# A change to a kernel

A Trainium2 kernel in Tile for eight cores. Each change is traced through the code before it is run; then its result is given, and at the end why.

## The inputs

From the reference program:

~~~python
D_MODEL = 1024
BATCH = 1
SEQ = 512
DEPTH = 2
CHUNK = 64
MIX_WIDTH = D_MODEL
SSM_WIDTH = MIX_WIDTH // 2
SSM_GROUP_CH = 16
SSM_GROUPS = SSM_WIDTH // SSM_GROUP_CH
SSM_STATE = 64
DT_MIN = 1e-3
DT_MAX = 1e-1
ATTN_WIDTH = MIX_WIDTH - SSM_WIDTH
HEAD_DIM = 64
N_HEADS = ATTN_WIDTH // HEAD_DIM
Q_BLOCK = 128
IN_WIDTH = SSM_WIDTH + 3 * ATTN_WIDTH + N_HEADS
PEER_HEADS = 8
PEER_N_KEYS = 128
PEER_EXPERTS = PEER_N_KEYS * PEER_N_KEYS
PEER_TOPK = 16
PEER_QUERY_DIM = 128
PEER_HALF = PEER_QUERY_DIM // 2
PEER_BLOCK = 128
RMS_EPS = 1e-6
kernel_name = "hybrid_s5_fox_peer_trunk"
~~~

The reference program's inputs, by name, type and shape, before any split over the cores:

~~~text
x: bfloat16 [1, 512, 1024]
norm1_g: bfloat16 [2, 1024]
w_in: bfloat16 [2, 1024, 2056]
ssm_lambda_re: bfloat16 [2, 32, 64]
ssm_lambda_im: bfloat16 [2, 32, 64]
ssm_log_dt: bfloat16 [2, 32]
ssm_b_re: bfloat16 [2, 32, 64, 16]
ssm_b_im: bfloat16 [2, 32, 64, 16]
ssm_c_re: bfloat16 [2, 32, 16, 64]
ssm_c_im: bfloat16 [2, 32, 16, 64]
ssm_d: bfloat16 [2, 32, 16]
ssm_w_glu: bfloat16 [2, 512, 512]
ssm_b_glu: bfloat16 [2, 512]
fox_b_f: bfloat16 [2, 8]
g_ssm_out: bfloat16 [2, 512]
g_attn_out: bfloat16 [2, 512]
w_o: bfloat16 [2, 1024, 1024]
norm2_g: bfloat16 [2, 1024]
peer_w_q: bfloat16 [2, 1024, 1024]
peer_keys: bfloat16 [2, 8, 2, 128, 64]
peer_u: bfloat16 [2, 16384, 1024]
peer_v: bfloat16 [2, 16384, 1024]
norm_f: bfloat16 [1024]
~~~

## The kernel

This version passes the check below. Parts that the changes do not touch are left out, as marked.

~~~python
import math
import concourse.bass as bass
from concourse import mybir
F32 = mybir.dt.float32
BF = mybir.dt.bfloat16
U32 = mybir.dt.uint32
ALU = mybir.AluOpType
ACTF = mybir.ActivationFunctionType
AX = mybir.AxisListType
RG = [list(range(8))]
EPS = 1e-6
NEG = -1e30
# ... lines 13 to 29 left out
def kernel(tc, ins, outs):
# ... lines 31 to 33 left out
    clk = dict(PE=0.0, ACT=0.0, DVE=0.0, POOL=0.0, SP=0.0, DMA=0.0)
    W, R, EV = {}, {}, {}
# ... lines 36 to 41 left out
    def free(ap):
        n = 1
        for d in ap.shape[1:]:
            n *= d
        return n
    def note(eng, outs, inns, cost, lat=0.12):
        t = clk[eng]
# ... lines 49 to 58 left out
        clk[eng] = t
# ... lines 60 to 65 left out
    class Eng:
        def __init__(self, e, name):
            self.e, self.n = e, name
        def __getattr__(self, op):
# ... lines 70 to 72 left out
            def g(*a, **k):
# ... lines 74 to 78 left out
                if self.n == "PE":
                    mv = k["rhs"] if op == "matmul" else inns[0]
                    c = free(k["rhs"]) if op == "matmul" else mv.shape[0]
# ... lines 82 to 98 left out
                return f(*a, **k)
            return g
    V, S, G, T = Eng(nc.vector, "DVE"), Eng(nc.scalar, "ACT"), Eng(nc.gpsimd, "POOL"), Eng(nc.tensor, "PE")
    def dma(out_, in_, q="SP"):
        n = free(out_) * out_.shape[0] * 2
        t = clk[q] = clk[q] + 0.5
        for v in (W.get(nm(out_)), R.get(nm(out_))):
            if v:
# ... lines 107 to 113 stand in the diff
    def sig(name, *deps):
        EV[name] = max([now[0]] + [W[nm(x)][0] for x in deps])
    def ready(need):
        t = 0.0
        for x in need or ():
            if isinstance(x, str):
                if x not in EV:
                    return None
# ... lines 122 to 125 left out
    def run(gens):
        st = [[g, None] for g in gens]
        while st:
# ... lines 129 to 140 left out
            now[0] = max(now[0], clk["PE"])
    with ExitStack() as es:
        const = es.enter_context(tc.sbuf_pool(name="const", bufs=1))
        wts = es.enter_context(tc.sbuf_pool(name="wts", bufs=1, reuse_waits="tile"))
        ssm = es.enter_context(tc.sbuf_pool(name="ssm", bufs=1))
        big = es.enter_context(tc.sbuf_pool(name="big", bufs=1, reuse_waits="tile"))
        work = es.enter_context(tc.sbuf_pool(name="work", bufs=1, reuse_waits="tile"))
        two = es.enter_context(tc.sbuf_pool(name="two", bufs=2, reuse_waits="tile"))
        uv_ = es.enter_context(tc.sbuf_pool(name="uv", bufs=16, reuse_waits="tile"))
        pmm = es.enter_context(tc.psum_pool(name="pmm", bufs=4))
        ppo = es.enter_context(tc.psum_pool(name="ppo", bufs=2))
        ptr = es.enter_context(tc.psum_pool(name="ptr", bufs=1))
        def mm_t(name="mm"):
            return pmm.tile([128, 512], F32, tag="mm", name=name)
        def mmb_t(name="mmb"):
            return pmm.tile([128, 1024], BF, tag="mm", name=name)
# ... lines 157 to 162 left out
        def gather(dst, src, pat, kind="rearrange"):
# ... lines 164 to 171 left out
            for d in dst:
                clk["DMA"] = max(clk["DMA"], t + 1.0) + free(d[:]) * d[:].shape[0] * (4 if d[:].dtype == F32 else 2) / 350e3
            for x in dst:
                W[nm(x)] = (clk["DMA"] + 1.2, "DMA")
            for x in src:
                R[nm(x)] = (clk["DMA"], "DMA")
# ... lines 178 to 186 left out
        pre = preS.enter_context(tc.sbuf_pool(name="pre", bufs=1, reuse_waits="tile"))
# ... lines 188 to 191 left out
        G.memset(wraw[:, :, 65:66], 0.0)
# ... lines 193 to 196 left out
        G.memset(identf[:], 1.0)
        G.affine_select(identf[:], identf[:], pattern=[[-1, 128]], compare_op=ALU.is_equal, fill=0.0, base=0, channel_multiplier=1)
# ... lines 199 to 201 left out
        G.memset(neghalf[:], -0.5)
        sg = const.tile([128, 1], F32, name="sg")
        G.memset(sg[0:64, :], 1.0)
        G.memset(sg[64:128, :], -1.0)
        ix = const.tile([128, 81], F32, name="ix")
        kw = dict(channel_multiplier=0, allow_small_or_imprecise_dtypes=True)
        G.iota(ix[:, 0:9], pattern=[[1, 9]], base=0, **kw)
        G.iota(ix[:, 9:17], pattern=[[-1, 8]], base=7, **kw)
        G.iota(ix[:, 17:81], pattern=[[1, 64]], base=0, **kw)
        iota_n = const.tile([128, 128], BF, name="iota_n")
        G.iota(iota_n[:], pattern=[[1, 128]], base=0, **kw)
        cmask = const.tile([128, 128], F32, name="cmask")
        G.memset(cmask[:], 0.0)
        G.affine_select(cmask[:], cmask[:], pattern=[[-1, 128]], compare_op=ALU.is_ge, fill=NEG, base=0, channel_multiplier=1)
        ones_c = const.tile([128, 1], F32, name="ones_c")
        G.memset(ones_c[:], 1.0)
        ones_b = const.tile([1, 128], BF, name="ones_b")
        G.memset(ones_b[:], 1.0)
        id2 = const.tile([64, 16], BF, name="id2")
        G.memset(id2[:], 0.0)
        selb = const.tile([128, 2, 32], BF, name="selb")
        G.memset(selb[:], 0.0)
        sel1 = const.tile([128, 16], F32, name="sel1")
        wpl = const.tile([128, 4, 240], BF, name="wpl")
        G.memset(wpl[:], 0.0)
# ... lines 227 to 231 left out
        MT = ssm.tile([128, 8, 128], F32, name="MT")
        Q1 = ssm.tile([128, 8, 8, 16], F32, name="Q1")
        Q2 = ssm.tile([128, 8, 8, 16], F32, name="Q2")
        WT = ssm.tile([128, 8, 128], F32, name="WT")
        WT2 = ssm.tile([128, 8, 128], F32, name="WT2")
        lam = pre.tile([8, 2, 128], BF, name="lam")
        for c_, nm_ in enumerate(("ssm_lambda_re", "ssm_lambda_im")):
            dma(lam[:, c_, 0:64], ins[nm_].rearrange("l g p -> (l g) p"), "ACT")
        ldt = pre.tile([128, 8], BF, name="ldt")
        dma(ldt[:], ins["ssm_log_dt"][:].rearrange("l g -> (l g)").unsqueeze(0).to_broadcast([128, 8]), "ACT")
        dd = pre.tile([8, 16], BF, name="dd")
        dma(dd[:], ins["ssm_d"][:].rearrange("l g h -> (l g) h"), "ACT")
# ... lines 244 to 248 left out
        for t_, a, b in ((X1b, "ssm_b_re", "ssm_b_im"), (X2b, "ssm_b_im", "ssm_b_re")):
            dma(t_[0:64], ins[a].rearrange("l g p h -> p (l g) h"), "POOL")
            dma(t_[64:128], ins[b].rearrange("l g p h -> p (l g) h"), "POOL")
# ... lines 252 to 260 left out
        for H in range(2):
            xb = work.tile([32, 1024], BF, tag=("th", "ysb")[H], name="xb")
            dma(xb[:], ins["x"][0, bass.ds(pid * 32 + 256 * H, 32), :])
            xbs.append(xb)
        def rstd_of(ssq, P, n, scale, name):
            t = two.tile([128, 4], F32, tag="rs", bufs=6, name=name)
            V.tensor_scalar(t[0:P, 0:n], ssq, scale, EPS, op0=ALU.mult, op1=ALU.add)
            r = two.tile([128, 4], F32, tag="rs", bufs=6, name=name + "r")
            G.tensor_tensor(r[0:P, 0:n], t[0:P, 0:n], neghalf[0:P, 0:n], op=ALU.pow)
            return r
        def sumsq(src, n, acc=None):
            P = src.shape[0]
            junk = work.tile([128, 1024], BF, tag="junk", name="junk")
            if acc is None:
                acc = two.tile([32, 1], F32, tag="ssq", bufs=6, name="ssq")[:]
            S.activation(junk[0:P, 0:n], src, ACTF.Square, accum_out=acc)
            return acc
        def trans8(src, gcol, hi, lo):
# ... lines 279 to 282 left out
            gb = gains[:, gcol : gcol + 8].unsqueeze(2).to_broadcast([128, 8, 32])
            if lo is None:
                V.tensor_tensor(hi, pv3, gb, op=ALU.mult)
                return
            t = work.tile([128, 8, 32], F32, tag="trt", name="trt")
            V.tensor_tensor(t[:], pv3, gb, op=ALU.mult)
            S.copy(hi, t[:])
            V.tensor_tensor(lo, t[:], hi, op=ALU.subtract)
# ... lines 291 to 298 stand in the diff
            for c_ in range(2):
                T.transpose(pp[:, 8 * c_ : 8 * c_ + 8], lam[:, c_, :], identb[0:8, 0:8])
            T.transpose(pp[:, 16:24], dd8[:].rearrange("n s h -> n (s h)"), identb[0:8, 0:8])
            lrli = pre.tile([128, 24], F32, name="lrli")
            V.tensor_copy(lrli[:], pp[:, 0:24])
            lr, li = lrli[:, 0:8], lrli[:, 8:16]
            lrd = pre.tile([128, 8], F32, name="lrd")
            V.tensor_tensor(lrd[:], lr, dt[:], op=ALU.mult)
# ... lines 307 to 309 left out
            def frac(dst, src, shape, t):
                V.tensor_scalar(t, src, MAGIC, MAGIC, op0=ALU.add, op1=ALU.subtract)
                V.tensor_tensor(dst, src, t, op=ALU.subtract)
# ... lines 313 to 318 left out
            def outer(dst, vec, lo, hi):
                n = hi - lo
                V.tensor_tensor(dst, vec.unsqueeze(2).to_broadcast([128, 8, n]), ix[:, lo:hi].unsqueeze(1).to_broadcast([128, 8, n]), op=ALU.mult)
            mag = pre.tile([128, 8, 17], F32, name="mag")
            outer(mag[:], lrd[:], 0, 17)
            S.activation(mag[:], mag[:], ACTF.Exp)
            outer(ang[:, 0, :, 0:17], tu[:], 0, 17)
            outer(ang[:, 0, :, 17:81], t8[:], 17, 81)
            fr3 = work.tile([128, 8, 81], F32, tag="fw", name="fr3")
# ... lines 328 to 330 left out
            S.activation(ang[:], ang[:], ACTF.Sin, scale=TWO_PI_LO)
            shared.update(lrli=lrli, mag=mag, ang=ang)
        def ssm_prep(l):
            ls = slice(4 * l, 4 * l + 4)
            lrli, mag, ang = shared["lrli"], shared["mag"][:, ls, :], shared["ang"][:, :, ls, :]
            lr, li, dcol = lrli[:, 4 * l : 4 * l + 4], lrli[:, 8 + 4 * l : 12 + 4 * l], lrli[:, 16:24]
            def pt_(shape, name):
                return pre.tile(shape, F32, tag=name, name=name)
            if l == 0:
                G.tensor_copy(CN[:, :, 1, 1, :], CN[:, :, 0, 0, :])
                G.tensor_copy(CN[:, :, 1, 0, :], CN[:, :, 0, 1, :])
# ... lines 342 to 345 left out
            CT1x = pt_([128, 4, 64], "CT1x")
            G.memset(CT1x[:], 0.0)
            CT2 = pt_([128, 4, 16], "CT2")
# ... lines 349 to 351 left out
            V.tensor_copy(CT2[:], pc[:, 64:128].rearrange("p (g h) -> p g h", h=16))
            CT1 = CT1x[:, :, 0:16]
            Pi = pt_([128, 4, 17], "Pi")
            Pr = pt_([128, 4, 17], "Pr")
            sPi = pt_([128, 4, 17], "sPi")
            yield [CT2]
            V.tensor_tensor(Pi[:], mag, ang[:, 0, :, 0:17], op=ALU.mult)
            V.tensor_tensor(Pr[:], mag, ang[:, 1, :, 0:17], op=ALU.mult)
            V.tensor_scalar(sPi[:], Pi[:], sg[:, 0:1], None, op0=ALU.mult)
            yield [sPi]
            sc = pt_([128, 8, 4], "sc")
            nr, den, q0, q1, zr, zi, szi, rden = [sc[:, k_, :] for k_ in range(8)]
            ar, ai = Pr[:, :, 1], Pi[:, :, 1]
# ... lines 365 to 368 left out
            yield [sc]
            V.tensor_scalar(nr, ar, 1.0, None, op0=ALU.subtract)
# ... lines 371 to 374 left out
            yield [sc]
            V.tensor_tensor(q0, ai, lr, op=ALU.mult)
            V.tensor_tensor(q1, nr, li, op=ALU.mult)
            V.tensor_tensor(zi, q0, q1, op=ALU.subtract)
            V.tensor_tensor(zi, zi, rden, op=ALU.mult)
            V.tensor_scalar(szi, zi, sg[:, 0:1], None, op0=ALU.mult)
            zrb, szb = zr.unsqueeze(2).to_broadcast([128, 4, 16]), szi.unsqueeze(2).to_broadcast([128, 4, 16])
            Bb1 = pt_([128, 4, 16], "Bb1")
            Bb2 = pt_([128, 4, 16], "Bb2")
            tb = pt_([128, 4, 16], "tb")
            X1, X2 = X1b[:, ls, :], X2b[:, ls, :]
            V.tensor_tensor(Bb1[:], X1, zrb, op=ALU.mult)
            V.tensor_tensor(tb[:], X2, szb, op=ALU.mult)
            V.tensor_tensor(Bb1[:], Bb1[:], tb[:], op=ALU.subtract)
# ... lines 389 to 393 left out
            Vp = pt_([128, 4, 15, 16], "Vp")
            G.memset(Vp[:, :, 8:15, :], 0.0)
            tq = work.tile([128, 4, 8, 16], F32, tag="fw", name="tq")
            SH = [128, 4, 8, 16]
            def pw(t, lo):
                return t[:, :, lo : lo + 8].unsqueeze(3).to_broadcast(SH)
            def hb(t):
                return t.unsqueeze(2).to_broadcast(SH)
# ... lines 402 to 407 stand in the diff
                T.transpose(pw_[:, 128 * g : 128 * g + 128], Vp[:, g, 0:8, :].rearrange("p e h -> p (e h)"), identf[:])
            pwv = pw_[:].rearrange("p (g a q) -> p g a q", g=4, a=2)
            S.copy(WT[:, ls, :], pw_[:].rearrange("p (g q) -> p g q", g=4))
            w2 = WT2[:, ls, :].rearrange("p g (a q) -> p g a q", a=2)
            S.copy(w2[:, :, 0, :], pwv[:, :, 1, :])
            S.activation(w2[:, :, 1, :], pwv[:, :, 0, :], ACTF.Copy, scale=-1.0)
            V.tensor_copy(SIN[:, ls, :], ang[:, 0, :, 17:81])
            V.tensor_copy(COS[:, ls, :], ang[:, 1, :, 17:81])
            V.tensor_copy(DEC[:, ls], mag[:, :, 8])
            khl = pre.tile([64, 4, 240], BF, tag="khl", name="khl")
            for gp_ in range(2):
# ... lines 419 to 423 left out
                S.copy(kv, pk[0:64, 0:480])
                V.tensor_tensor(kv[32:64], pk[32:64, 0:480], kv[32:64], op=ALU.subtract)
            yield [khl]
            pm = mm_t("pmT")
            for g in range(4):
                for s in range(8):
                    T.matmul(pm[:, 128 * g + 16 * s : 128 * g + 16 * s + 16], lhsT=khl[:, g, 16 * (7 - s) : 16 * (15 - s)], rhs=id2[:], start=True, stop=True)
            for g in range(4):
# ... lines 432 to 447 stand in the diff
        for H in range(2):
            hs.append(big.tile([32, 1024], F32, tag="h", bufs=2, name="h"))
        def start():
            ssq = const.tile([128, 4], F32, name="ssq4")
            xT = [big.tile([128, 8, 256], BF, tag="xall", bufs=2, name="xT") for H in range(2)]
            L[0]["x"] = xT
            yield [grow]
            gp = tr_t(BF)
            T.transpose(gp[:, 0:16], grow[:], identb[0:16, 0:16])
            V.tensor_copy(gains[:, 0:16], gp[:, 0:16])
            for t in range(4):
                sumsq(xnat[:, t, :], 1024, ssq[:, t : t + 1])
# ... lines 460 to 466 stand in the diff
            V.tensor_copy(rbc[:], r4[:])
            yield [wraw]
# ... lines 469 to 475 stand in the diff
            yield [rbc]
            prb = mm_t("prb")
            for t in range(4):
                T.matmul(prb[:, 128 * t : 128 * t + 128], lhsT=rbc[:, t : t + 1].to_broadcast([128, 128]), rhs=identf[:], start=True, stop=True)
            S.copy(RB, prb[:])
            sig("x0", whi)
        def small():
# ... lines 483 to 487 left out
            for H in range(2):
                G.tensor_copy(hs[H][:], xbs[H][:])
# ... lines 490 to 493 left out
            gp = tr_t(BF)
            T.transpose(gp[:, 0:32], grow2[:], identb[0:32, 0:32])
            V.tensor_copy(gains[:, 16:48], gp[:, 0:32])
        def loads(l):
            d = L[l]
            if l == 1:
                yield "proj0_1"
                whi = wts.tile([128, 8, 258], BF, tag="whi", name="whi")
                load_wi(1, whi)
                d["w"] = [whi]
                yield "tok0_1"
            d["wglu"] = wts.tile([128, 4, 512], BF, tag="wglu", name="wglu")
            dma(d["wglu"][:], ins["ssm_w_glu"][l].rearrange("(k p) c -> p k c", p=128))
            d["bglu"] = wts.tile([1, 512], BF, tag="bglu", name="bglu")
            dma(d["bglu"][:], ins["ssm_b_glu"][l].unsqueeze(0))
            sig("wglu%d" % l, d["wglu"], d["bglu"])
            kn = two.tile([128, 8, 2, 64], BF, tag="ur", name="kn")
            dma(kn[:], ins["peer_keys"][l].rearrange("h a n d -> n h a d"))
            kbd = wts.tile([128, 8, 2, 128], BF, tag="kbd", name="kbd")
            d["kbd"] = kbd
            G.memset(kbd[:], 0.0)
# ... lines 515 to 520 left out
            S.copy(kbd[64:128, :, 1, :], pkv[64:128])
# ... lines 522 to 526 left out
            sig("wo%d" % l, d["wo"])
# ... lines 528 to 533 left out
            sig("loads%d" % l, d["wq"])
        def utrans(l):
            d = L[l]
            d["UT"] = []
            for e in range(16):
                if l == 1:
                    yield "v0_3_%d" % (e // 2)
                    ur = two.tile([128, 1024], BF, tag="ur", name="ur")
# ... lines 542 to 544 left out
                else:
                    EV["u0e%d" % e] = W["u0_%d" % e][0]
                    yield "u0e%d" % e
                    urv = ubuf[:, e % 8, :]
                pu = ut_t() if e % 2 == 0 else mmb_t("utr")
                for k in range(8):
                    T.transpose(pu[:, 128 * k : 128 * k + 128], urv[:, 128 * k : 128 * k + 128], identb[:])
                if l == 0 and e < 8:
# ... lines 553 to 560 stand in the diff
            sig("ut%d" % l)
        def norm1(l, H):
            d = L[l]
            yield "h%d_%d" % (l, H)
            h = hs[H]
            r = rstd_of(sumsq(h[:], 1024), 32, 1, 1.0 / 1024, "r1")
            yield [r]
            xn = work.tile([32, 1024], F32, tag="fw", name="xn")
# ... lines 569 to 571 left out
            xa = big.tile([128, 8, 8, 32], BF, tag="xall", bufs=2, name="xa")
            gather([xa], [xh], ["R p k t -> S p R k t"], "repeat")
            d.setdefault("x", []).append(xa)
            sig("x%d_%d" % (l, H), xa)
        def mixer(l, H):
            d = L[l]
# ... lines 578 to 581 left out
            if H == 1:
                yield "mix%d_0" % l
            W = d["w"]
            nA = len(W)
# ... lines 586 to 589 left out
            if H == 0:
# ... lines 591 to 593 left out
                G.memset(d["vaug"][:, :, 64:65], 1.0)
            kaug, vaug, Zall = d["kaug"], d["vaug"], d["Zall"]
            def proj(dst, c0, c1):
                i = 0
                for k in range(8):
                    for a in range(nA):
                        T.matmul(dst, lhsT=W[a][:, k, c0:c1], rhs=xm(k), start=(i == 0), stop=(i == 8 * nA - 1))
                        i += 1
            def scaled(dst, src, P0, P1, eng=None):
                if l == 0:
                    V.tensor_tensor(dst, src, RB[P0:P1, c_], op=ALU.mult)
                else:
                    S.copy(dst, src)
            pkf = mm_t("pkf")
            proj(pkf[0:65, 0:256], 0, 65)
            fw = work.tile([128, 4, 256], F32, tag="fw", name="fw")
            fa, fm, fr_ = [fw[64:65, q_, :] for q_ in range(3)]
# ... lines 611 to 614 left out
            S.preload_act_table_set("natural_log_exp_and_others")
            S.activation(fa, fsrc, ACTF.Abs, bias=fbf[64:65, l : l + 1])
            V.tensor_scalar(fm, fsrc, fbf[64:65, l : l + 1], 0.0, op0=ALU.add, op1=ALU.min)
            S.activation(fa, fa, ACTF.Exp, scale=-1.0)
            S.activation(fa, fa, ACTF.Ln, bias=1.0)
            scaled(kaug[0:64, c_], pkf[0:64, 0:256], 0, 64)
            V.tensor_tensor(fa, fa, fm, op=ALU.subtract)
            init = 0.0 if H == 0 else kaug[64:65, 255:256]
            V.tensor_tensor_scan(kaug[64:65, c_], ones_c[64:65, 0:1].to_broadcast([1, 256]), fa, init, op0=ALU.mult, op1=ALU.add)
# ... lines 624 to 626 left out
            qaug = work.tile([65, 256], F32, tag="qaug", name="qaug")
            G.memset(qaug[64:65, :], 8.0)
# ... lines 629 to 632 left out
            G.tensor_copy(uhl[0:64, :], utf[:])
            V.tensor_tensor(uhl[64:128, :], utf[:], uhl[0:64, :], op=ALU.subtract)
# ... lines 635 to 639 left out
            sig("proj%d_%d" % (l, H))
# ... lines 641 to 647 left out
            S.copy(Uc[:].rearrange("p g c -> p (g c)"), pu_[:, 0:128])
# ... lines 649 to 653 left out
            S.copy(va[:, :, 0:64], pvv)
            V.tensor_tensor(va[:, :, 65:129], pvv, va[:, :, 0:64], op=ALU.subtract)
            yield [kaug, qaug]
            Ps = []
            for jj in range(2):
# ... lines 659 to 662 left out
                mx = two.tile([128, 1], F32, tag="mx", name="mx")
                V.tensor_reduce(mx[:], ps[:, 0:n], axis=AX.X, op=ALU.max)
                nb = two.tile([128, 1], F32, tag="nb", name="nb")
                V.tensor_scalar(nb[:], mx[:], -0.125, None, op0=ALU.mult)
                P = two.tile([128, 512], BF, tag="P", name="P")
                S.activation(P[:, 0:n], ps[:, 0:n], ACTF.Exp, bias=nb[:, 0:1], scale=0.125)
# ... lines 669 to 678 left out
            ls = slice(4 * l, 4 * l + 4)
            pxv = px[:, 0:256].rearrange("p (a g c) -> p a g c", a=2, g=4)
            V.tensor_tensor(Z[:], pxv[:, 0], COS[:, ls, cs], op=ALU.mult)
            V.tensor_tensor(Z2[:], pxv[:, 1], SIN[:, ls, cs], op=ALU.mult)
            V.tensor_tensor(Z[:], Z[:], Z2[:], op=ALU.add)
            for g in range(4):
                n = 4 * l + g
                init = 0.0 if H == 0 else Zall[:, g, 31:32]
                V.tensor_tensor_scan(Zall[:, g, cs], DEC[:, n : n + 1].to_broadcast([128, 32]), Z[:, g, :], init, op0=ALU.mult, op1=ALU.add)
            ZC = work.tile([128, 4, 32], F32, tag="ZC", name="ZC")
            ZS = work.tile([128, 4, 32], F32, tag="ZS", name="ZS")
            if H == 0:
                G.memset(ZC[:, :, 0:1], 0.0)
                G.memset(ZS[:, :, 0:1], 0.0)
            o0 = 1 - H
            a0, a1 = (0, 31) if H == 0 else (31, 63)
            V.tensor_tensor(ZC[:, :, o0:32], Zall[:, :, a0:a1], COS[:, ls, a0:a1], op=ALU.mult)
            V.tensor_tensor(ZS[:, :, o0:32], Zall[:, :, a0:a1], SIN[:, ls, a0:a1], op=ALU.mult)
            yield Ps
            PT = work.tile([128, 4, 256], BF, tag="PT", name="PT")
            for jj in range(2):
                j = 2 * H + jj
                pt = tr_t(BF)
# ... lines 702 to 708 stand in the diff
                o_ = py[0:32, 128 * g : 128 * g + 128]
                T.matmul(o_, lhsT=Uc[:, g, :], rhs=MT[:, n, :], start=True, stop=False)
                T.matmul(o_, lhsT=ZC[:, g, :], rhs=Q1[:, n].rearrange("p s h -> p (s h)"), start=False, stop=False)
                T.matmul(o_, lhsT=ZS[:, g, :], rhs=Q2[:, n].rearrange("p s h -> p (s h)"), start=False, stop=True)
            ysb = work.tile([32, 8, 64], F32, tag="ysb", name="ysb")
            S.activation(ysb[:].rearrange("p s (g h) -> p g s h", g=4), py[0:32, :].rearrange("p (g s h) -> p g s h", g=4, s=8), ACTF.Gelu_apprx_tanh)
            yield [PT]
            att = work.tile([32, 8, 64], F32, tag="att", name="att")
            for jj in range(2):
# ... lines 718 to 725 left out
                rz = two.tile([32, 4, 1], F32, tag="rz", name="rz")
                V.reciprocal(rz[:], pov[:, :, 64:65])
                V.tensor_tensor(att[:, 4 * jj : 4 * jj + 4, :], pov[:, :, 0:64], rz[:].to_broadcast([32, 4, 64]), op=ALU.mult)
            ain = work.tile([32, 8, 64], F32, tag="ain", name="ain")
            sin_ = work.tile([32, 8, 64], F32, tag="sin", name="sin")
            gather([sin_, ain], [ysb, att], ["R (S q) s f -> S (q s) R f", "R t S f -> S t R f"])
            d["in%d" % H] = (sin_, ain)
            sig("mix%d_%d" % (l, H))
            sig("a2a%d_%d" % (l, H), ain, sin_)
        def token(l, H):
            d = L[l]
            hl = l == 0
            yield "a2a%d_%d" % (l, H)
            if H == 1:
                yield "tok%d_0" % l
            h = hs[H]
            sin_, ain = d["in%d" % H]
            gv = sin_[:].rearrange("p R f -> p (R f)")
            av = ain[:].rearrange("p R f -> p (R f)")
            pg = tr_t(F32)
            for k in range(4):
                T.transpose(pg[:, 32 * k : 32 * k + 32], gv[:, 128 * k : 128 * k + 128], identf[0:32, 0:32])
            ghl = work.tile([128, 2, 128], BF, tag="ghl", name="ghl")
# ... lines 749 to 754 stand in the diff
            nA = 2 if hl else 1
            for k in range(4):
                for a in range(nA):
                    T.matmul(pz[0:32, :], lhsT=ghl[:, a, 32 * k : 32 * k + 32], rhs=d["wglu"][:, k, :], start=False, stop=(k == 3 and a == nA - 1))
# ... lines 759 to 768 stand in the diff
            trans8(mixed, 32 + 8 * l, mhl[:, :, 0, :], mhl[:, :, 1, :] if hl else None)
            yield [mhl, "wo%d" % l]
            sq2 = []
            for hf in range(2):
                c_ = slice(512 * hf, 512 * hf + 512)
                pw2 = mm_t("pwo")
                for k in range(8):
                    lt = mhl[:, k].rearrange("p a t -> p (a t)") if hl else mhl[:, k, 0, :]
                    T.matmul(pw2[0 : 32 * nA, :], lhsT=lt, rhs=d["wo"][:, k, c_], start=(k == 0), stop=(k == 7))
                V.tensor_tensor(h[:, c_], h[:, c_], pw2[0:32, :], op=ALU.add)
                if hl:
                    V.tensor_tensor(h[:, c_], h[:, c_], pw2[32:64, :], op=ALU.add)
                sq2.append(sumsq(h[:, c_], 512))
            V.tensor_tensor(sq2[0], sq2[0], sq2[1], op=ALU.add)
            r2 = rstd_of(sq2[0], 32, 1, 1.0 / 1024, "r2")
            hn = work.tile([32, 1024], F32, tag="mixed", name="hn")
            V.tensor_scalar(hn[:], h[:], r2[0:32, 0:1], None, op0=ALU.mult)
            yield [hn]
            hh_ = work.tile([128, 8, 32], BF, tag="hh", name="hh")
            hlo = work.tile([128, 8, 32], BF, tag="hlo", name="hlo") if hl else None
            trans8(hn, 16 + 8 * l, hh_[:], hlo[:] if hl else None)
# ... lines 790 to 796 stand in the diff
            for hh in range(8):
                for k in range(8):
                    for a in range(nA):
                        T.matmul(pq[:, 32 * hh : 32 * hh + 32], lhsT=wq[:, k, 128 * hh : 128 * hh + 128], rhs=(hh_, hlo)[a][:, k, :], start=(k == 0 and a == 0), stop=(k == 7 and a == nA - 1))
# ... lines 801 to 808 stand in the diff
                for a in range(nA):
                    T.matmul(psc[32 * hg : 32 * hg + 32, 256 * h2_ : 256 * h2_ + 256], lhsT=qhl[:, a, hh, :], rhs=d["kbd"][:, hh].rearrange("p a n -> p (a n)"), start=(a == 0), stop=(a == nA - 1), tile_position=(0, 32 * hg))
            sc_ = work.tile([128, 4, 128], F32, tag="sc", name="sc")
# ... lines 812 to 825 stand in the diff
            cand = work.tile([128, 2, 16, 16], F32, tag="sc", name="cand")
            tv = top[:].rearrange("p (h a) i -> p h a i", a=2)
            SH4 = [128, 2, 16, 16]
# ... lines 829 to 843 stand in the diff
            S.activation(ex[:], ex[:], ACTF.Exp)
            es_ = work.tile([128, 2, 1], F32, tag="es", name="es")
            V.tensor_reduce(es_[:], ex[:], axis=AX.X, op=ALU.add)
            V.reciprocal(es_[:], es_[:])
            V.tensor_tensor(D[:, 2], ex[:], es_[:].to_broadcast([128, 2, 16]), op=ALU.mult)
            pij = work.tile([128, 2, 2, 16], U32, tag="pij", name="pij")
            V.tensor_scalar(pij[:, 0], pos[:], 4, None, op0=ALU.logical_shift_right)
            V.tensor_scalar(pij[:, 1], pos[:], 15, None, op0=ALU.bitwise_and)
            pijf = work.tile([128, 2, 2, 16], BF, tag="pijf", name="pijf")
# ... lines 853 to 865 stand in the diff
                    sl_ = slice(32 * hg, 32 * hg + 32)
                    T.transpose(pd[sl_, 32 * q_ : 32 * q_ + 32], D[sl_, q_].rearrange("p a b -> p (a b)"), identb[sl_, sl_], tile_position=(32 * hg, 32 * hg))
            DT = work.tile([128, 3, 32], F32, tag="DT%d" % H, name="DT")
            V.tensor_copy(DT[:].rearrange("p a b -> p (a b)"), pd[:, 0:96])
            d["DT%d" % H] = DT
            sig("dt%d_%d" % (l, H), DT)
        lateP = {}
        def prep1():
# ... lines 874 to 876 left out
            lateP["p"] = es.enter_context(tc.sbuf_pool(name="late", bufs=2, reuse_waits="tile"))
            sig("late")
        def u_stage(l, H):
            d = L[l]
            yield "hall%d_%d" % (l, H)
            if H == 1:
                yield "u%d_0" % l
            hall = d["hall%d" % H]
# ... lines 885 to 888 left out
            for e in range(16):
                if e % 2 == 0:
                    yield "ut%d_%d" % (l, e + 1)
                    pa = mm_t("pa")
                for k in range(8):
                    T.matmul(pa[:, 256 * (e % 2) : 256 * (e % 2) + 256], lhsT=d["UT"][e][:, k, :], rhs=hall[:, :, k, :], start=(k == 0), stop=(k == 7))
                if e % 2 == 1:
                    S.activation(act[:, e - 1 : e + 1, :].rearrange("p e t -> p (e t)"), pa[:], ACTF.Gelu_apprx_tanh)
                    if H == 1:
                        for e2 in (e - 1, e):
                            vt = uv_.tile([128, 1024], BF, tag="uv", name="vt")
# ... lines 900 to 902 left out
            sig("u%d_%d" % (l, H), act)
        def g_stage(l):
            d = L[l]
            yield "tok%d_1" % l
            yield "late"
            gbuf = big.tile([128, 4, 8, 16, 16], BF, tag="wo", name="gbuf")
            late = lateP["p"]
            for j in range(4):
                H = j // 2
                if j % 2 == 0:
                    yield "dt%d_%d" % (l, H)
                if j >= 2:
                    yield "c%d_%d" % (l, j - 2)
                DT = d["DT%d" % H]
                gs, gr = gbuf[:, j % 2], gbuf[:, 2 + j % 2]
                for b4 in range(4):
# ... lines 919 to 927 stand in the diff
                    pgt = mm_t("pgt")
                    for t4, (A, B) in enumerate(AB):
                        T.matmul(pgt[:, 128 * t4 : 128 * t4 + 128], lhsT=B[:], rhs=A[:], start=True, stop=True)
                    dst = gs.rearrange("p S n i -> p i (S n)")[:, 4 * b4 : 4 * b4 + 4, :]
                    S.copy(dst, pgt[:].rearrange("p (t n) -> p t n", t=4))
                    yield [gbuf] if b4 % 2 else None
                gather([gr], [gs], ["R p S n i -> S p R n i"])
                d["gr%d" % j] = gr
                sig("g%d_%d" % (l, j), gbuf)
        def c_stage(l):
            d = L[l]
            for j in range(4):
                H = j // 2
                yield "g%d_%d" % (l, j)
                yield "u%d_%d" % (l, H)
                if j >= 2:
                    yield "v%d_%d" % (l, j - 2)
                gr = d["gr%d" % j]
                cf = lateP["p"].tile([128, 16, 8, 16], BF, tag="cf", bufs=2, name="cf")
                av_ = d["act%d" % H][:].rearrange("p n (R j i) -> p R n j i", R=8, j=2)
                for R_ in range(8):
                    V.tensor_tensor(cf[:, :, R_, :], av_[:, R_, :, j % 2, :], gr[:, R_], op=ALU.mult)
                d["cf%d" % j] = cf
                sig("c%d_%d" % (l, j), cf)
        def v_stage(l):
            d = L[l]
            yield "u%d_1" % l
            for j in range(4):
                yield "c%d_%d" % (l, j)
                cf = d["cf%d" % j]
                po1 = po_t("po1")
                po2 = po_t("po2")
                for e in range(16):
                    for hf, pp_ in ((0, po1), (1, po2)):
                        T.matmul(pp_[:], lhsT=cf[:, e].rearrange("p R i -> p (R i)"), rhs=d["VT"][e][:, 512 * hf : 512 * hf + 512], start=(e == 0), stop=(e == 15))
                    if e % 2 == 1:
                        sig("v%d_%d_%d" % (l, j, e // 2))
# ... lines 965 to 971 stand in the diff
                sig("v%d_%d" % (l, j))
                sig("pr%d_%d" % (l, j), pr)
        def r_stage(l, H):
            d = L[l]
            yield "pr%d_%d" % (l, 2 * H)
            yield "pr%d_%d" % (l, 2 * H + 1)
            h = hs[H]
            for hf in range(2):
                c_ = slice(512 * hf, 512 * hf + 512)
                pp_ = mm_t("psum")
                for jj in range(2):
                    T.matmul(pp_[0:32, :], lhsT=selb[:, jj, :], rhs=d["pr%d" % (2 * H + jj)][:, c_], start=(jj == 0), stop=(jj == 1))
                V.tensor_tensor(h[:, c_], h[:, c_], pp_[0:32, :], op=ALU.add)
            sig("h%d_%d" % (l + 1, H), h)
        def final(H):
            yield "h2_%d" % H
            nfb = work.tile([32, 1024], BF, tag="sc", name="nfb")
            if True:
                dma(nfb[:], ins["norm_f"][:].unsqueeze(0).to_broadcast([32, 1024]))
            h = hs[H]
            r = rstd_of(sumsq(h[:], 1024), 32, 1, 1.0 / 1024, "rf")
# ... lines 993 to 995 left out
            gather([fall], [fo], ["R p d -> S p R d"], "repeat")
            yield [fall]
            nc.sync.dma_start(out=out[0, 256 * H : 256 * H + 256].rearrange("(R r) d -> r R d", r=32), in_=fall[:])
        def prep0():
# ... lines 1000 to 1002 left out
                V.tensor_tensor(wpl[:, g, 112:128], identf[:, 16 * g : 16 * g + 16], identf[:, 64 + 16 * g : 80 + 16 * g], op=ALU.add)
            yield [lam, ldt, dd]
            ssm_pre0()
            yield [CN, X1b, X2b]
            yield from ssm_prep(0)
        with tc.manual_schedule(engines={mybir.EngineType.PE, mybir.EngineType.Activation, mybir.EngineType.DVE}):
            gens = [start(), prep0(), small(), loads(0)]
# ... lines 1010 to 1016 stand in the diff
            run(gens)
~~~

## The check

Each version is built for the chip and then run in the instruction-level simulator with its race detector on. The run must end, and the outputs must be finite and agree with the reference within bounds. A version can fail by a data race, a semaphore race, a deadlock, NaN or inf, wrong values, a read of memory that it has not written, or a refusal by the build. The simulator fills memory that was never written with NaN and refuses most reads of bytes that still belong to an earlier tile. Tile gives a tile its slot at its first write; tiles of one tag take their slots in the order in which the code first writes them, while other ready work may be reordered; a deadlock over slots is found when the kernel is built. The race detector takes semaphore waits and drains, with what follows from them, as order. Queue order serves between TensorE's matmuls and transposes, except in the row-tile case below; on another engine it does not order a compute instruction's write after an earlier compute instruction's read, whatever the distance. It also counts as data races, when nothing orders them, two engines on one PSUM bank and 32-partition quadrant, reads included; two matmuls from different row tiles of one tiling mode into one bank and quadrant; and two Pool instructions in which different Q7 cores both read or both write the same 16 partitions, the cores being counted from each operand's start partition. A wait on an engine's compute instruction covers its earlier compute instructions. Most reads of SBUF or PSUM bytes last written under another tensor's name are refused, padding included.

## Change 1, to the kernel above

~~~diff
--- before.py
+++ after.py
@@ -107,7 +107,8 @@
                 t = max(t, v[0])
         if q == "SP":
             clk[q] = t
-        clk["DMA"] = max(clk["DMA"], t) + max(0.05, n / 340e3)
+        c = n / 340e3 * (2.4 if out_.shape[-1] * 2 < 512 else 1.0)
+        clk["DMA"] = max(clk["DMA"], t) + max(0.05, c)
         W[nm(out_)] = (clk["DMA"] + 1.6, "DMA")
         {"SP": nc.sync, "ACT": nc.scalar, "POOL": nc.gpsimd}[q].dma_start(out=out_, in_=in_)
     now = [0.0]
@@ -291,8 +292,8 @@
         shared = {}
         def ssm_pre0():
             dd8 = pre.tile([8, 8, 16], BF, name="dd8")
-            G.tensor_copy(dd8[:], dd[:].unsqueeze(1).to_broadcast([8, 8, 16]))
-            G.tensor_copy(lam[:, :, 64:128], lam[:, :, 0:64])
+            V.tensor_copy(dd8[:], dd[:].unsqueeze(1).to_broadcast([8, 8, 16]))
+            V.tensor_copy(lam[:, :, 64:128], lam[:, :, 0:64])
             dt = pre.tile([128, 8], F32, name="dt")
             S.activation(dt[:], ldt[:], ACTF.Exp)
             pp = tr_t(BF)
@@ -402,6 +403,17 @@
             V.tensor_tensor(Vp[:, :, 0:8, :], pw(Pr, 9), hb(Bb1[:]), op=ALU.mult)
             V.tensor_tensor(tq[:], pw(sPi, 9), hb(Bb2[:]), op=ALU.mult)
             V.tensor_tensor(Vp[:, :, 0:8, :], Vp[:, :, 0:8, :], tq[:], op=ALU.subtract)
+            q1_, q2_ = Q1[:, ls], Q2[:, ls]
+            CT2n = pt_([128, 4, 16], "CT2n")
+            V.tensor_scalar(CT2n[:], CT2[:], -1.0, None, op0=ALU.mult)
+            tq = work.tile([128, 4, 8, 16], F32, tag="att", name="tq")
+            G.tensor_tensor(q1_, pw(Pr, 1), hb(CT1), op=ALU.mult)
+            G.tensor_tensor(tq[:], pw(Pi, 1), hb(CT2[:]), op=ALU.mult)
+            G.tensor_tensor(q1_, q1_, tq[:], op=ALU.subtract)
+            tq2 = work.tile([128, 4, 8, 16], F32, tag="ysb", name="tq2")
+            G.tensor_tensor(q2_, pw(Pr, 1), hb(CT2n[:]), op=ALU.mult)
+            G.tensor_tensor(tq2[:], pw(Pi, 1), hb(CT1), op=ALU.mult)
+            G.tensor_tensor(q2_, q2_, tq2[:], op=ALU.subtract)
             yield [Vp]
             pw_ = mm_t("pwT")
             for g in range(4):
@@ -432,16 +444,6 @@
                 n = 4 * l + g
                 V.scalar_tensor_tensor(MT[:, n, :], identf[:], dcol[:, n : n + 1], pm[:, 128 * g : 128 * g + 128], op0=ALU.mult, op1=ALU.add)
             yield [MT]
-            q1_, q2_ = Q1[:, ls], Q2[:, ls]
-            tq = work.tile([128, 4, 8, 16], F32, tag="fw", name="tq")
-            V.tensor_tensor(q1_, pw(Pr, 1), hb(CT1), op=ALU.mult)
-            V.tensor_tensor(tq[:], pw(Pi, 1), hb(CT2[:]), op=ALU.mult)
-            V.tensor_tensor(q1_, q1_, tq[:], op=ALU.subtract)
-            yield [Q1]
-            V.tensor_tensor(q2_, pw(Pr, 1), hb(CT2[:]), op=ALU.mult)
-            tq2 = work.tile([128, 4, 8, 16], F32, tag="fw", name="tq2")
-            V.tensor_tensor(tq2[:], pw(Pi, 1), hb(CT1), op=ALU.mult)
-            V.scalar_tensor_tensor(q2_, q2_, -1.0, tq2[:], op0=ALU.mult, op1=ALU.subtract)
             sig("prep%d" % l, WT2)
         L = [dict(), dict()]
         hs = []
@@ -460,7 +462,7 @@
                 p = mmb_t("xt")
                 for k in range(8):
                     T.transpose(p[:, 128 * k : 128 * k + 128], xnat[:, t, 128 * k : 128 * k + 128], identb[:])
-                V.tensor_copy(xT[t // 2][:, :, 128 * (t % 2) : 128 * (t % 2) + 128], p[:].rearrange("p (k c) -> p k c", k=8))
+                (V.tensor_copy if t % 2 else S.copy)(xT[t // 2][:, :, 128 * (t % 2) : 128 * (t % 2) + 128], p[:].rearrange("p (k c) -> p k c", k=8))
                 yield None
             r4 = rstd_of(ssq[:], 128, 4, 1.0 / 1024, "r4")
             rbc = const.tile([128, 4], F32, name="rbc")
@@ -469,7 +471,7 @@
             whi = wts.tile([128, 8, 258], BF, tag="whi", name="whi")
             L[0]["w"] = [whi, wlo0]
             for k in range(0, 8, 2):
-                wt_ = work.tile([128, 2, 258], F32, tag="sc", name="wt_")
+                wt_ = work.tile([128, 2, 258], F32, tag=("sc", "ain")[k // 2 % 2], name="wt_")
                 V.tensor_tensor(wt_[:], wraw[:, k : k + 2, :], gains[:, k : k + 2].unsqueeze(2).to_broadcast([128, 2, 258]), op=ALU.mult)
                 S.copy(whi[:, k : k + 2, :], wt_[:])
                 V.tensor_tensor(wlo0[:, k : k + 2, :], wt_[:], whi[:, k : k + 2, :], op=ALU.subtract)
@@ -553,8 +555,10 @@
                     load_u0(e + 8)
                 ut = uv_.tile([128, 8, 128], BF, tag="uv", name="ut")
                 utv = ut[:].rearrange("p k c -> p (k c)")
-                S.copy(utv[:, 0:512], pu[:, 0:512])
-                V.tensor_copy(utv[:, 512:1024], pu[:, 512:1024])
+                if l == 1 and e % 3 == 2:
+                    V.tensor_copy(utv, pu[:])
+                else:
+                    S.copy(utv, pu[:])
                 d["UT"].append(ut)
                 sig("ut%d_%d" % (l, e), ut)
                 yield [d["UT"][max(0, e - 1)]]
@@ -702,7 +706,7 @@
                 for kt in range(j + 1):
                     T.transpose(pt[:, 128 * kt : 128 * kt + 128], Ps[jj][:, 128 * kt : 128 * kt + 128], identb[:])
                 V.tensor_copy(PT[:, 0 : j + 1, 128 * jj : 128 * jj + 128], pt[:, 0 : 128 * (j + 1)].rearrange("p (k q) -> p k q", q=128))
-            yield [ZC, ZS, MT]
+            yield [ZC, ZS, MT, Q2]
             py = mm_t("py")
             for g in range(4):
                 n = 4 * l + g
@@ -749,6 +753,9 @@
             S.copy(ghl[:, 0], pg[:, 0:128])
             if hl:
                 V.tensor_tensor(ghl[:, 1], pg[:, 0:128], ghl[:, 0], op=ALU.subtract)
+            ra = rstd_of(sumsq(av, 512), 32, 1, 1.0 / 512, "ra")
+            mixed = work.tile([32, 1024], F32, tag="mixed", name="mixed")
+            V.tensor_scalar(mixed[:, 512:1024], av, ra[0:32, 0:1], None, op0=ALU.mult)
             yield [ghl, "wglu%d" % l]
             pz = mm_t("pz")
             T.matmul(pz[0:32, :], lhsT=ones_b[:, 0:32], rhs=d["bglu"][:], start=True, stop=False)
@@ -759,10 +766,7 @@
             th = work.tile([32, 512], F32, tag="th", name="th")
             S.activation(th[:], pz[0:32, :], ACTF.Tanh, scale=0.5)
             V.scalar_tensor_tensor(th[:], th[:], 1.0, gv, op0=ALU.add, op1=ALU.mult)
-            ra = rstd_of(sumsq(av, 512), 32, 1, 1.0 / 512, "ra")
             rs = rstd_of(sumsq(th[:], 512), 32, 1, 0.25 / 512, "rsm")
-            mixed = work.tile([32, 1024], F32, tag="mixed", name="mixed")
-            V.tensor_scalar(mixed[:, 512:1024], av, ra[0:32, 0:1], None, op0=ALU.mult)
             V.tensor_scalar(mixed[:, 0:512], th[:], rs[0:32, 0:1], 0.5, op0=ALU.mult, op1=ALU.mult)
             yield [mixed]
             mhl = work.tile([128, 8, 2, 32], BF, tag="mhl", name="mhl")
@@ -790,7 +794,8 @@
             hall = big.tile([128, 8, 8, 32], BF, tag="hall", bufs=2, name="hall")
             gather([hall], [hh_], ["R p k t -> S p R k t"], "repeat")
             d["hall%d" % H] = hall
-            yield [hh_, "loads%d" % l] + ([hlo] if hl else [])
+            sig("hall%d_%d" % (l, H), hall)
+            yield [hh_, "loads%d" % l] + ([hlo] if hl else []) + (["psc%d_0" % l] if H else [])
             qhl = work.tile([128, 2, 8, 32], BF, tag="qhl", name="qhl")
             pq = mm_t("pq")
             wq = d["wq"]
@@ -801,8 +806,17 @@
             S.copy(qhl[:, 0].rearrange("p h t -> p (h t)"), pq[:, 0:256])
             if hl:
                 V.tensor_tensor(qhl[:, 1].rearrange("p h t -> p (h t)"), pq[:, 0:256], qhl[:, 0].rearrange("p h t -> p (h t)"), op=ALU.subtract)
-            sig("hall%d_%d" % (l, H), hall)
-            yield [qhl]
+            d["qhl%d" % H] = qhl
+            sig("qhl%d_%d" % (l, H), qhl)
+            sig("tok%d_%d" % (l, H))
+        def router(l, H):
+            d = L[l]
+            hl = l == 0
+            nA = 2 if hl else 1
+            yield "qhl%d_%d" % (l, H)
+            if H == 1:
+                yield "rt%d_0" % l
+            qhl = d["qhl%d" % H]
             psc = mm_t("psc")
             for hh in range(8):
                 hg, h2_ = hh // 2, hh % 2
@@ -812,14 +826,21 @@
             S.copy(sc_[:].rearrange("p r n -> p (r n)"), psc[:])
             top = work.tile([128, 4, 16], F32, tag="top", name="top")
             tix = work.tile([128, 4, 16], U32, tag="tix", name="tix")
-            sig("tok%d_%d" % (l, H))
-            for q_ in range(4):
-                s2 = two.tile([128, 128], F32, tag="s2", name="s2")
-                V.max(top[:, q_, 0:8], sc_[:, q_, :])
-                V.max_index(tix[:, q_, 0:8], top[:, q_, 0:8], sc_[:, q_, :])
-                V.match_replace(s2[:], top[:, q_, 0:8], sc_[:, q_, :], NEG)
-                V.max(top[:, q_, 8:16], s2[:])
-                V.max_index(tix[:, q_, 8:16], top[:, q_, 8:16], s2[:])
+            sig("psc%d_%d" % (l, H))
+            for qq in range(0, 4, 2):
+                qs = (qq, qq + 1)
+                s2 = [two.tile([128, 128], F32, tag="c2", name="s2") for q_ in qs]
+                for q_ in qs:
+                    V.max(top[:, q_, 0:8], sc_[:, q_, :])
+                for q_ in qs:
+                    V.max_index(tix[:, q_, 0:8], top[:, q_, 0:8], sc_[:, q_, :])
+                for q_ in qs:
+                    V.match_replace(s2[q_ - qq][:], top[:, q_, 0:8], sc_[:, q_, :], NEG)
+                yield [s2[1]]
+                for q_ in qs:
+                    V.max(top[:, q_, 8:16], s2[q_ - qq][:])
+                for q_ in qs:
+                    V.max_index(tix[:, q_, 8:16], top[:, q_, 8:16], s2[q_ - qq][:])
                 yield [tix]
             tixf = work.tile([128, 4, 16], BF, tag="tixf", name="tixf")
             V.tensor_copy(tixf[:], tix[:])
@@ -829,15 +850,20 @@
             V.tensor_tensor(cand[:], tv[:, :, 0, :].unsqueeze(3).to_broadcast(SH4), tv[:, :, 1, :].unsqueeze(2).to_broadcast(SH4), op=ALU.add)
             best = work.tile([128, 2, 16], F32, tag="best", name="best")
             pos = work.tile([128, 2, 16], U32, tag="pos", name="pos")
+            cq = [cand[:, q_].rearrange("p i j -> p (i j)") for q_ in range(2)]
+            c2 = [two.tile([128, 256], F32, tag="c2", bufs=2, name="c2") for q_ in range(2)]
             for q_ in range(2):
-                cq = cand[:, q_].rearrange("p i j -> p (i j)")
-                c2 = two.tile([128, 256], F32, tag="c2", bufs=1, name="c2")
-                V.max(best[:, q_, 0:8], cq)
-                V.max_index(pos[:, q_, 0:8], best[:, q_, 0:8], cq)
-                V.match_replace(c2[:], best[:, q_, 0:8], cq, NEG)
-                V.max(best[:, q_, 8:16], c2[:])
-                V.max_index(pos[:, q_, 8:16], best[:, q_, 8:16], c2[:])
-                yield [pos]
+                V.max(best[:, q_, 0:8], cq[q_])
+            for q_ in range(2):
+                V.max_index(pos[:, q_, 0:8], best[:, q_, 0:8], cq[q_])
+            for q_ in range(2):
+                V.match_replace(c2[q_][:], best[:, q_, 0:8], cq[q_], NEG)
+            yield [c2[1]]
+            for q_ in range(2):
+                V.max(best[:, q_, 8:16], c2[q_][:])
+            for q_ in range(2):
+                V.max_index(pos[:, q_, 8:16], best[:, q_, 8:16], c2[q_][:])
+            yield [pos]
             D = work.tile([128, 3, 2, 16], BF, tag="D", name="D")
             ex = work.tile([128, 2, 16], F32, tag="ex", name="ex")
             V.tensor_tensor(ex[:], best[:], best[:, :, 0:1].to_broadcast([128, 2, 16]), op=ALU.subtract)
@@ -853,13 +879,15 @@
             V.tensor_copy(pijf[:], pij[:])
             txv = tixf[:].rearrange("p (h a) i -> p h a i", a=2)
             for a in range(2):
-                eq = two.tile([128, 2, 16, 16], BF, tag="c2", bufs=1, name="eq")
+                eq = two.tile([128, 2, 16, 16], BF, tag="c2", bufs=2, name="eq")
+                E_ = G
                 for q_ in range(2):
                     V.tensor_tensor(eq[:, q_], pijf[:, a, q_, :].unsqueeze(2).to_broadcast([128, 16, 16]), iota_n[:, 0:16].unsqueeze(1).to_broadcast([128, 16, 16]), op=ALU.is_equal)
-                V.tensor_tensor(eq[:], eq[:], txv[:, :, a, :].unsqueeze(2).to_broadcast(SH4), op=ALU.mult)
+                E_.tensor_tensor(eq[:], eq[:], txv[:, :, a, :].unsqueeze(2).to_broadcast(SH4), op=ALU.mult)
                 with nc.allow_low_precision("one-hot sums of small integers are exact"):
                     V.tensor_reduce(D[:, a], eq[:], axis=AX.X, op=ALU.add)
                 yield [D]
+            sig("rt%d_%d" % (l, H))
             pd = tr_t(BF)
             for q_ in range(3):
                 for hg in range(4):
@@ -919,9 +947,10 @@
                     AB = []
                     for t4 in range(4):
                         t_ = 16 * (j % 2) + 4 * b4 + t4
-                        A = late.tile([128, 128], BF, tag="A", bufs=7, name="A")
-                        B = late.tile([128, 128], BF, tag="B", bufs=7, name="B")
-                        V.tensor_scalar(A[:], iota_n[:], DT[:, 0, t_ : t_ + 1], None, op0=ALU.is_equal)
+                        pool_ = t4 % 2 == 1
+                        A = late.tile([128, 128], BF, tag="AP" if pool_ else "A", bufs=4, name="A")
+                        B = late.tile([128, 128], BF, tag="B", bufs=6, name="B")
+                        (G if pool_ else V).tensor_scalar(A[:], iota_n[:], DT[:, 0, t_ : t_ + 1], None, op0=ALU.is_equal)
                         V.tensor_scalar(B[:], iota_n[:], DT[:, 1, t_ : t_ + 1], DT[:, 2, t_ : t_ + 1], op0=ALU.is_equal, op1=ALU.mult)
                         AB.append((A, B))
                     yield [B]
@@ -965,7 +994,7 @@
                         yield None
                 part = lateP["p"].tile([128, 1024], BF, tag="part", name="part")
                 S.copy(part[:, 0:512], po1[:])
-                V.tensor_copy(part[:, 512:1024], po2[:])
+                S.copy(part[:, 512:1024], po2[:])
                 pr = lateP["p"].tile([128, 1024], BF, tag="pr", name="pr")
                 gather([pr], [part], ["R (S i) d -> S (R i) d"])
                 d["pr%d" % j] = pr
@@ -1010,7 +1039,7 @@
             for l in range(2):
                 if l == 1:
                     gens += [norm1(1, 0), norm1(1, 1)]
-                gens += [r_stage(l, 0), r_stage(l, 1), token(l, 0), token(l, 1), mixer(l, 0), mixer(l, 1), g_stage(l), c_stage(l)]
+                gens += [r_stage(l, 0), r_stage(l, 1), token(l, 0), token(l, 1), mixer(l, 0), mixer(l, 1), router(l, 0), router(l, 1), g_stage(l), c_stage(l)]
                 if l == 0:
                     gens += [loads(1)]
             gens += [prep1(), u_stage(0, 0), u_stage(0, 1), v_stage(0), u_stage(1, 0), u_stage(1, 1), v_stage(1), utrans(0), utrans(1), final(0), final(1)]
~~~

### Trace

1. Hunks in order.
   - `dma`: only the clock estimate `c`.
   - `ssm_pre0`: `dd8` and upper `lam` copies, Pool to DVE.
   - `ssm_prep`: Q1/Q2 arithmetic, DVE to Pool and earlier; new `CT2n`; scratch tags `att`, `ysb` in place of `fw`.
   - `start`: xT copies alternate ACT/DVE; `wt_` alternates tags `sc`/`ain`.
   - `utrans`: one whole-bank copy on ACT or DVE.
   - `mixer`: yield adds `Q2`.
   - `token`: `ra` and half of `mixed` earlier; `hall` signal earlier; the tail becomes `router` with signals `qhl`, `psc`, `rt`; `tok` moves ahead of the scores.
   - `router`: top-k in pairs, `s2` into tag `c2`, two `c2` buffers, one `eq` multiply on Pool.
   - `g_stage`: odd A on Pool under `AP`, 4 buffers; A 7 to 4, B 7 to 6.
   - `v_stage`: both `part` halves on ACT. Last hunk: routers enter `gens`.

2. `dma` cost. `out_.shape[-1] * 2 < 512` is build-time arithmetic. It can move the trace order of generators but emits no instruction.

3. `ssm_pre0`. `V.tensor_copy(lam[:, :, 64:128], lam[:, :, 0:64])` reads columns the two DMAs wrote and writes disjoint ones. The transposes of `lam` and `dd8` follow in the trace, so Tile's tracking supplies waits for the DMAs and for DVE.

4. Q1/Q2 values. Old Q2 was `-(Pr*CT2) - Pi*CT1`. New Q2 is `Pr*CT2n - Pi*CT1` with `CT2n = -CT2`: the same. Q1 is unchanged. `CT2n` is written by DVE in full, `[128,4,16]`, before Pool reads it. All operands are SBUF F32 starting at partition 0 with three free dimensions. The Trainium skill's GPSIMD page gives core k partitions 16k to 16k+15, so each in-place subtract stays on one core's share.

5. Scratch tags. `tq` is 4*8*16*4 = 2048 bytes, equal to `att` (8*64*4). `tq2` is 2048, equal to `ysb` and to the second `xb` (1024*2). Can `tq2` overwrite `xb` before `small` copies it? `xb` in tag `ysb` is written by the earlier DMA and `tq2` takes the slot only after release. Its reader `G.tensor_copy(hs[H][:], xbs[H][:])` is also on Pool, so queue order would not protect a write after a read. The slot release is Tile's to wait for, and the dependent Pool chain (q1 subtract needs the tq product) adds a wait on Pool itself, covering earlier Pool instructions.

6. Layer 1 scratch. Mixer writes `ysb`, yields on PT, writes `att`, then gathers both. Suppose `tq`, `tq2` are traced in that gap: `tq2` waits for the gather, the gather for `att`, and `att` for `tq`, which Pool ends two steps before `tq2`. Pool is outside the manually scheduled set, so the gather can pass the blocked multiply. No DVE, ACT or PE work in the rest of the prep needs Q2. The chain has an end.

7. Q2's read. `py` uses `Q1[:, n]` and `Q2[:, n]`. The writes now precede MT's in the trace, so wherever MT is traced before the mixer, Q2 is too. Removed yields were scheduling hints; the data waits come from Tile.

8. `start` and `utrans`. k = 0,2,4,6 gives `sc, ain, sc, ain`; 2*258*4 = 2064 bytes, so `ain` grows by 16 plus padding. Each `wt_` is last read by the DVE subtract before its tag returns. Each PSUM tile `p` or `pu` is evacuated by one engine; previously two engines shared `pu`. The growth also includes 256 bytes for CT2n.

9. `token`. `ra` reads `av`, which arrived with the signal `a2a`, and is consumed before the yield, so no `rs` slot is held. `mixed[:, 512:1024]` and `[:, 0:512]` are both written before trans8. `hn` reuses `mixed` after its readers; token(l,1) waits for `tok%d_0`, after `hn`.

10. `qhl`, one buffer. Token H=1 yields on `psc%d_0`, signalled after router 0's matmuls read `qhl`, so the old reads are traced first. Router H=1 waits for `rt%d_0`; after that signal router 0 runs through `pd` and `DT` without a yield, so D, top, tix and the rest are free in trace order. Token(1,0) lies behind r_stage(0,0), v_stage and collectives, long after router(0,1) becomes eligible.

11. `tok0_1` and `kbd`. loads(1) yields `"tok0_1"` and then does `kbd = wts.tile(... tag="kbd")` with one buffer and `G.memset(kbd[:], 0.0)`. Formerly that signal followed the scores; now router(0,1) still has to read layer 0's `kbd`. `sig("tok..")` has no dependencies, so loads(1) may well trace the memset first. The memset then waits for the release by router(0,1)'s matmuls; Pool can run other work.

12. Is there a cycle? ACT's `S.copy(kbd[64:128, :, 1, :], pkv[64:128])` waits for that memset. If it were traced before router(0,0)'s `S.activation(ex[:], ...)`, then ex waits behind it on ACT, `pd` on PE waits for D, and router(0,1)'s scores stand behind `pd`: a deadlock. That needs router(0,0) unfinished after token(0,1) has done its whole chain and after the 512 KiB `wglu` and 256 KiB `kn` loads. Router(0,0) begins at `qhl0_0`, while token(0,1) still needs mixer H=1, its exchange and its projections. Router also stands before loads(1) in `gens`. Lines 515-520 and the body of `run` are left out, so the order is not settled; the likely one has no cycle.

13. Router pairs. In `c2` with two slots: s2 pair, s2 pair, c2 pair, eq pair. Each pair's last reads (`max_index`, for eq the reduce) precede the next first write. Trip qq=0 uses q 0,1; qq=2 uses 2,3; `s2[q_ - qq]` is index 0,1. Space: two 512-byte s2 buffers go, one 1024-byte buffer comes. The Pool multiply on `eq` has SBUF bf16 operands from partition 0; the reduce waits for it.

14. `g_stage`. Each b4 uses two A, two AP, four B. B's 4 then 4 over 6 slots wraps onto tiles whose matmuls were traced in the prior trip; A and AP hold two trips. Buffer total 14 stays 14. Pool's `tensor_scalar` reads `iota_n` and DT, SBUF both. `gbuf` under tag `wo` follows `tok`, and `wo` is read before `hn`.

15. `v_stage`. `po1` and `po2` are read by ACT alone, each in its bank, both halves of `part` written before the gather.

16. Weighing: no certain fault appears. The riskiest access is layer 1's `kbd` write against router(0,1), closed by the slot release and, probably, by router(0,0) ending before `kn` arrives; a slot deadlock is the main alternative. The forecast is a pass.

Verdict before the run: it passes the check (chance of passing: 66 in 100).

### Result

The version deadlocked.

~~~text
concourse.bass_interp.DeadlockException: Deadlock detected!
Tile kbd_1967 (needed by I-1968, InstMemset from kernel.py::99) is waiting for a slot of tag 'kbd' (without tag= or offset=, a tile's tag is its name) of pool 'wts' (bufs=1); all of that tag's slots are held by kbd_236.
Tile qaug_3300 (needed by I-3301, InstMemset from kernel.py::99) is waiting for a slot of tag 'qaug' (without tag= or offset=, a tile's tag is its name) of pool 'work' (bufs=1); all of that tag's slots are held by qaug_2911.
Tile ur_3511 (needed by I-3512, InstDMACopy from kernel.py::113) is waiting for a slot of tag 'ur' (without tag= or offset=, a tile's tag is its name) of pool 'two' (bufs=2); all of that tag's slots are held by ur_3142, ur_3271.
Tile pa_2105 (needed by I-2106, InstMatmult from kernel.py::99) is waiting for a slot of tag 'mm' of pool 'pmm' (bufs=4); all of that tag's slots are held by pa_1981, pa_2017, pa_2039, pa_2083.
Tile vt_2123 (needed by I-2124, InstDMACopy from kernel.py::113) is waiting for a slot of tag 'uv' of pool 'uv' (bufs=16); all of that tag's slots are held by ut_1074, ut_1085, ut_1207, ut_1218, ut_765, ut_776, ut_937, ut_948, vt_1999, vt_2001, vt_2035, vt_2037, vt_2057, vt_2059, vt_2101, vt_2103.
If the tiles on a line above must be live at the same time, raise bufs= for their tag or give some of them another tag.
Core 0, ins I-1978, InstTensorCopy from kernel.py::99 deadlocked waiting for instruction I-1968, InstMemset from kernel.py::99 to complete in instruction I-1978
Core 0, ins I-1979, InstTensorCopy from kernel.py::99 deadlocked waiting for instruction I-1978, InstTensorCopy from kernel.py::99 to complete in instruction I-1979
Core 0, ins I-2013, InstMaxIndex from kernel.py::99 deadlocked waiting for instruction I-2006, InstTensorTe
~~~

## Trying a fix

Steps 11 and 12 name this cycle: memset I-1968 of kbd_1967 waits for kbd_236, copies I-1978 and I-1979 wait behind it, and I-2013 is likely router(0,0)'s `V.max_index`. The early `tok` signal set it off. `loads(1)` must wait for `psc0_1`, traced after router(0,1)'s matmuls.

~~~diff
--- before.py
+++ after.py
@@ -504,5 +504,5 @@
                 load_wi(1, whi)
                 d["w"] = [whi]
-                yield "tok0_1"
+                yield "psc0_1"
             d["wglu"] = wts.tile([128, 4, 512], BF, tag="wglu", name="wglu")
             dma(d["wglu"][:], ins["ssm_w_glu"][l].rearrange("(k p) c -> p k c", p=128))
~~~

The last reads of layer 0's `kbd` now precede the memset and its dependent copies in the trace, so no blocked copy stands before them on ACT or DVE. `psc0_1` implies `tok0_1` and needs nothing from `loads(1)`; `loads1` also keeps token(1,0)'s `qhl` behind router(0,1). No space is added. The later loads change the trace order, and the left-out `wo` lines, the scratch shared with the second prep, or a race hidden by the deadlock could still fail. Chance of passing: 73 in 100.

The patched version passed the check.

The pass confirms that waiting for `psc0_1` removes the deadlock, and no second fault shows; the patched version was not run on a chip. The patch cures the fault for the check and keeps every hunk of the change. It holds the layer 1 `wglu`, `bglu` and `kn` loads back as well, although only the `kbd` write needs the wait; before the change they too were traced behind the score matmuls. The printed messages show the memset, the two copies and `I-2013`, and break off there. The way back to router(0,1)'s matmuls, which step 12 draws through `pd`, is inferred from the code. It does not prove any hunk alone.

## Why change 1 failed

With one slot, the new tile's first write waits for the old tile's last reader. On a manually scheduled engine, work traced behind a dependant of that write cannot pass it. The old tile's readers must therefore need nothing that is traced behind that dependant. Tracing them before the write is the plain way to get this. Before the change, `loads(1)` resumed on a `tok` signal that stood after the score matmuls, which supplied this order.

On a chip. The build stops while the instructions are being ordered, so no program exists and nothing reaches a chip.

The trace in hindsight. Step 12 drew the cycle and then set it aside, and step 16 called a pass. It leaned on the 512 KiB `wglu` and 256 KiB `kn` loads and on `router(0, 0)` having an early start. Those sizes delay the execution of a copy and can at most shift the clock estimates that steer the trace; issue order on a manually scheduled engine is fixed by the trace, and no printed line of the failing version makes `loads(1)` wait for `rt0_0` or `psc0_1`. The printed top-k yields between its parts, and `rt0_0` comes only after both `yield [D]` trips, so other generators can trace in between. Step 12 was also too narrow in saying that the deadlock needs router(0,0) unfinished. The line on `pa_2105` points to a second way: `u_stage` reads its `pa` tiles on ACT, and if those reads stand behind the blocked copies, the next `pa` matmul gets no slot and holds every score matmul traced behind it on PE. Where the score matmuls stand in the trace is not printed.

The decisive comparison was in the diff: the place of the removed `sig("tok%d_%d" % (l, H))`, after `S.copy(sc_[:]...)`, against its new place at the end of `token`. Step 11 noted the move ("Formerly that signal followed the scores") without treating the loss as decisive. Its remark that Pool can run other work does not help, because the copies that wait for the memset are on engines that keep the traced order.

To carry over. When a signal is moved ahead of the last reader of a one-slot tile, check every generator that waits on it for a new first write of that tag, and require that the old tile's readers need nothing traced, on a manually scheduled engine, behind a dependant of that write; tracing them before the write is the plain way. Load times do not supply that order.
